# A change to a kernel

A Trainium2 kernel in raw Bass. Each change is traced through the code before it is run; then its result is given, and at the end why.

## The inputs

From the reference program:

~~~python
D_MODEL = 1024
BATCH = 1
SEQ = 256
DEPTH = 2
CHUNK = 64
WINDOW = 128
N_HEADS = 16
N_KV_HEADS = 4
HEAD_DIM = 64
GQA_GROUP = N_HEADS // N_KV_HEADS
ATTN_WIDTH = N_HEADS * HEAD_DIM
KV_WIDTH = N_KV_HEADS * HEAD_DIM
CONV_CH = 1024
CONV_WIDTH = 31
SC_CH = 1024
SC_WIDTH = 3
N_BRANCH = 3
FFN_HIDDEN = int(math.ceil(8 * D_MODEL / 3 / 256)) * 256
PLE_DIM = 256
N_BUCKETS = 32
MAX_DISTANCE = 128
EPS = 1e-6
NEG_INF = -1e30
IN_SPLITS = [ATTN_WIDTH, KV_WIDTH, KV_WIDTH, 2 * CONV_CH, SC_CH, SC_CH, SC_CH, N_BRANCH * D_MODEL]
IN_COLS = sum(IN_SPLITS)
kernel_name = "hybrid_gated_swa_conformer_shortconv_trunk"
_drawn_inputs = setup_inputs
def setup_inputs(seed: int = 0) -> dict:
    key = jax.random.key(seed)
    ks = jax.random.split(key, 24)
    f32 = jnp.float32
    def nrm(k, shape, scale):
        return jax.random.normal(k, shape, f32) * scale
    def gain(k, shape):
        return 1.0 + 0.05 * jax.random.normal(k, shape, f32)
    L = DEPTH
    return {
        "x": jax.random.normal(ks[0], (BATCH, SEQ, D_MODEL), f32),
        "p": jax.random.normal(ks[1], (L, BATCH, SEQ, PLE_DIM), f32),
        "rel_table": nrm(ks[2], (N_BUCKETS, N_HEADS), 0.5),
        "norm_mix": gain(ks[3], (L, D_MODEL)),
        "w_in": nrm(ks[4], (L, D_MODEL, IN_COLS), D_MODEL ** -0.5),
        "attn_sinks": nrm(ks[5], (L, N_HEADS), 0.5),
        "w_attn_out": nrm(ks[6], (L, ATTN_WIDTH, D_MODEL), ATTN_WIDTH ** -0.5),
        "conv_dw": nrm(ks[7], (L, CONV_WIDTH, CONV_CH), CONV_WIDTH ** -0.5),
        "conv_dw_bias": nrm(ks[8], (L, CONV_CH), 0.02),
        "conv_ln_gain": gain(ks[9], (L, CONV_CH)),
        "conv_ln_bias": nrm(ks[10], (L, CONV_CH), 0.02),
        "w_conv_out": nrm(ks[11], (L, CONV_CH, D_MODEL), CONV_CH ** -0.5),
        "sc_conv": nrm(ks[12], (L, SC_WIDTH, SC_CH), SC_WIDTH ** -0.5),
        "w_sc_out": nrm(ks[13], (L, SC_CH, D_MODEL), SC_CH ** -0.5),
        "w_mix_out": nrm(ks[14], (L, D_MODEL, D_MODEL), D_MODEL ** -0.5),
        "norm_ffn": gain(ks[15], (L, D_MODEL)),
        "w_ffn_gate": nrm(ks[16], (L, D_MODEL, FFN_HIDDEN), D_MODEL ** -0.5),
        "w_ffn_up": nrm(ks[17], (L, D_MODEL, FFN_HIDDEN), D_MODEL ** -0.5),
        "w_ffn_down": nrm(ks[18], (L, FFN_HIDDEN, D_MODEL), FFN_HIDDEN ** -0.5),
        "w_ple": nrm(ks[19], (L, PLE_DIM, D_MODEL), PLE_DIM ** -0.5),
        "norm_ple": gain(ks[20], (L, D_MODEL)),
        "w_ple_gate": nrm(ks[21], (L, D_MODEL, D_MODEL), D_MODEL ** -0.5),
        "norm_final": gain(ks[22], (D_MODEL,)),
    }
def setup_inputs(seed=0):
    import zlib
    import numpy as np
    out = dict(_drawn_inputs(seed))
    spreads = {}
    factors = {'attn_sinks': 8.0, 'conv_dw_bias': 3.298, 'conv_ln_bias': 7.046, 'norm_ple': 5.539}
    for name, (base, spread) in spreads.items():
        noise = np.random.default_rng([zlib.crc32(name.encode()), seed]).standard_normal(out[name].shape)
        drawn = base * np.exp(spread * noise) if base else spread * noise
        out[name] = __import__('jax').numpy.asarray(drawn.astype(out[name].dtype))
    for name, factor in factors.items():
        out[name] = (out[name] * factor).astype(out[name].dtype)
    return out
~~~

## The kernel

This version passes the check below. Parts that the changes do not touch are left out, as marked.

~~~python
from contextlib import ExitStack
import numpy as np
import concourse.bass as bass
from concourse import mybir
F32 = mybir.dt.float32
F32R = mybir.dt.float32r
ACT = mybir.ActivationFunctionType
ALU = mybir.AluOpType
AX_X = mybir.AxisListType.X
P = 128
D_MODEL = 1024
SEQ = 256
DEPTH = 2
CHUNK = 64
N_HEADS = 16
N_KV_HEADS = 4
HEAD_DIM = 64
CONV_WIDTH = 31
# ... lines 19 to 24 left out
NEG_INF = -1e30
DT = D_MODEL // P
FT = FFN_HIDDEN // P
PT = PLE_DIM // P
QT = N_HEADS * HEAD_DIM // P
KT = N_KV_HEADS * HEAD_DIM // P
TB = SEQ // P
CPAD = CONV_WIDTH - 1
# ... lines 33 to 39 left out
SECTIONS = [("cglu", 2 * DT, DT), ("qkv", 2 * KT + QT, DT), ("sc", 3 * DT, DT), ("attn_out", 2 * DT, DT),
            ("sc_out", 2 * DT, DT), ("conv_out", 2 * DT, DT), ("mix_out", DT, DT), ("ffn_a", 2 * FA, DT),
            ("down_a", DT, FA), ("ffn_b", 2 * FB, DT), ("down_b", DT, FB), ("ple", DT, PT), ("ple_gate", DT, DT)]
S0, C0, AFTER = {}, {}, []
# ... lines 44 to 55 left out
G_NEXT = CONV_W + CONV_WIDTH * DT
NPRM = G_NEXT + DT
UNITS = 2
REL = 2 * SEQ // 2 + CHUNK
KEYS = P + CHUNK
# ... lines 61 to 63 left out
POOL_ADDS = CONV_WIDTH - 1
POOL_STEPS = len(POOL_CONV) * POOL_ADDS
PRODUCTS = len(POOL_CONV) * CONV_WIDTH
PROD_RING = 4
CGLU_TAPS, QKV_TAPS, ATTN_TAPS = 5, 5, 4
CGLU_PRODUCTS, QKV_PRODUCTS, SC_PRODUCTS = 4, 4, 6
def _tap_order():
    order, done = [], [0] * DT
    for chunk in range(DT + (2 * KT + QT) // 2):
        for _ in range(CGLU_TAPS if chunk < DT else QKV_TAPS):
            left = [t for t in EARLY_CONV if t <= chunk and done[t] < CONV_WIDTH]
# ... lines 75 to 80 left out
    assert all(done[t] == CONV_WIDTH for t in EARLY_CONV)
    return in_cglu, order + [(t, k) for k in range(CONV_WIDTH) for t in LATE_CONV]
CGLU_DONE, DVE_TAPS = _tap_order()
EARLY_TAPS = CONV_WIDTH * len(EARLY_CONV)
# ... lines 85 to 87 left out
def build(nc, x, p, wstream, prm, gain, sink_rows, table, onehot, ident, out):
    ctx = ExitStack()
    with ctx:
# ... lines 91 to 120 left out
        kk = sb("kk", [P, KT, SEQ])
        vv = part
        v_tok = sb("v_tok", [P, TB, KT * P])
        bias = sb("bias", [P, N_HEADS, KEYS])
# ... lines 125 to 133 left out
        prms = sb("prms", [P, DEPTH, NPRM])
        gain0 = sb("gain0", [P, DT])
        sinks = sb("sinks", [P, DEPTH, QT * 2 * TB])
# ... lines 137 to 155 left out
        rel_stored = sem("rel_stored")
        bias_in = sem("bias_in")
        bias_ready = sem("bias_ready")
# ... lines 159 to 224 left out
        ple_added = sem("ple_added")
# ... lines 226 to 235 left out
        def _(sp):
# ... lines 237 to 243 left out
            with sp.Fori(1, DEPTH * CHUNKS // RAW_RING) as i:
# ... lines 245 to 252 left out
        def _(pe):
# ... lines 254 to 302 left out
                pe.wait_ge(sqsum_ready, q + 1)
                nc.tensor.matmul(psum[4][:, 0:SEQ], ones[:, :], sqsum[:, :], start=True, stop=False)
                for e in range(2):
                    pe.wait_ge(sq_ready, 2 * q + e + 1)
                    mm = nc.tensor.matmul(psum[4][:, 0:SEQ], ones[:, :], sq_last[e], start=False, stop=e == 1)
                mm.then_inc(ms_ready, 1)
            pe.wait_ge(tab_in, 32)
            nc.tensor.matmul(psum[5][0:N_HEADS, 0:REL], tab[:, :], hot, start=True, stop=True).then_inc(rel_made, 1)
# ... lines 311 to 317 stand in the diff
                          ready=scaled_ready(L * 3) if s == 2 * UNITS else None)
                for s in range(2 * KT + QT):
                    strip(L, S0["qkv"] + s, BPC * C0["qkv"] + DT * s, h_src, DT)
                def v_transpose():
                    for b in range(TB):
                        for t in range(KT):
                            if b == 0:
                                wait_read(pe, L, S0["qkv"] + KT + t, (S0["qkv"] + KT + t) % BANKS)
                            mm = nc.tensor.transpose(psum[6][:, b * KT * P + t * P:b * KT * P + (t + 1) * P],
                                                     vv[:, t, b * P:(b + 1) * P], idt[:, :])
                    mm.then_inc(vt_done, 1)
                def scores(t):
                    s = S0["qkv"] + 2 * KT + t
                    wait_read(pe, L, s, s % BANKS)
                    for e in range(2):
                        rows = slice(e * HEAD_DIM, (e + 1) * HEAD_DIM)
                        if t > 0:
                            pe.wait_ge(s_added, L * 2 * QT + 2 * (t - 1) + e + 1)
                        nc.tensor.matmul(psum[4 + e][:, 0:P], qm[rows, t, 0:P], kk[rows, t // 4, 0:P],
                                         start=True, stop=True)
                        nc.tensor.matmul(psum[4 + e][:, P:P + KEYS], qm[rows, t, P:SEQ], kk[rows, t // 4, CHUNK:SEQ],
                                         start=True, stop=True).then_inc(s_done, 1)
                def probs_transpose(t):
                    for e in range(2):
                        pe.wait_ge(probs_scaled, L * 2 * QT + 2 * t + e + 1)
                        if e == 0 and t > 0:
                            pe.wait_ge(attn_lo, L * QT + t)
# ... lines 345 to 350 left out
                def weigh_values(t):
                    g = 2 * (t // 4)
                    pe.wait_ge(pt_copied, L * 2 * QT + 2 * t + 2)
# ... lines 354 to 362 left out
                for j in range(C0["attn_out"] - C0["sc"]):
                    if 0 <= j - 2 < QT:
                        weigh_values(j - 2)
                    if j < QT:
                        scores(j)
                    strip(L, S0["sc"] + 2 * j, BPC * (C0["sc"] + j), h_src, DT)
                    strip(L, S0["sc"] + 2 * j + 1, BPC * (C0["sc"] + j) + DT, h_src, DT,
                          amid=(lambda: probs_transpose(j - 1)) if 0 <= j - 1 < QT else None)
# ... lines 371 to 378 left out
                with pe.Fori(0, 2) as i:
                    branch("attn_out", i, (act_hi, act_lo, 0), tiles_ready(attn_lo, L * QT))
# ... lines 381 to 388 left out
                with pe.Fori(0, 2) as i:
# ... lines 390 to 393 left out
                plain("mix_out", DT, DT, (act_hi, act_lo, DT), tiles_ready(mix_lo, L * DT))
# ... lines 395 to 405 left out
                with pe.Fori(1, FA // RING) as i:
# ... lines 407 to 409 left out
                with pe.Fori(0, FB // RING) as i:
# ... lines 411 to 413 left out
                    ffn_chunk("ffn_b", j)
                plain("down_b", DT, FB, (act_hi, act_lo, 0), tiles_ready(ffn_lo, L * FT + FA))
                pe.wait_ge(p_lo, L + 1)
                for m in range(DT):
                    if m == PLE_AHEAD:
                        mean_square(L * 3 + 2)
                    strip(L, S0["ple"] + m, BPC * C0["ple"] + m * PT, (act_hi, act_lo, FA), PT)
# ... lines 421 to 427 stand in the diff
        def _(act):
            act.dma_start(gain0[:, :], gain).then_inc(gain_in, 16)
            act.dma_start(tab[:, :], table).then_inc(tab_in, 16)
            act.dma_start(hot, onehot).then_inc(tab_in, 16)
            act.dma_start(idt[:, :], ident).then_inc(idt_in, 16)
            act.dma_start(sinks[:, :, :], sink_rows).then_inc(sinks_in, 16)
            def copy(o, i, **kw):
# ... lines 435 to 444 left out
            def square_last(ready, before=None):
                if before is None:
                    load_root_table()
                for e in range(2):
                    ready(DT - 2 + e)
                    if before is not None:
                        before(DT - 2 + e)
                    nc.scalar.activation(sq_last[e], xs[:, DT - 2 + e, :], ACT.Square).then_inc(sq_ready, 1)
            def root(q):
                act.wait_ge(ms_ready, q + 1)
                nc.scalar.activation(rstd[:, :], psum[4][:, 0:SEQ], ACT.Sqrt, bias=eps[:, :]).then_inc(std_ready, 1)
# ... lines 456 to 468 left out
            for k in range(2):
                half = slice(k * BPC * P // 2, (k + 1) * BPC * P // 2)
                act.wait_ge(raw_loaded[0] if k else half_loaded, 16)
                copy(w_hi[:, 0, half], w_raw[:, 0, half]).then_inc(hi_ready if k else half_ready, 1)
            for k in range(2):
                half = slice(k * DT // 2, (k + 1) * DT // 2)
                nc.scalar.activation(qm[:, half, :], xs[:, half, :], ACT.Square).then_inc(sq0_ready, 1)
# ... lines 476 to 485 stand in the diff
                    else:
                        round_chunk(L, c + RING, 2 * RING * i + AFTER[c], dn=(RING // RAW_RING) * i)
                def activate(u, s, func, partner, ds=0):
                    bank = s % BANKS
                    act.wait_ge(strip_done, L * STRIPS + 4 * ds + s + 1)
                    if partner is not None:
                        act.wait_ge(bank_read[partner % BANKS], L * USES + ds + partner // BANKS + 2)
                    nc.scalar.activation(gated[:, u % 2, :], psum[bank][:, 0:SEQ], func).then_inc(bank_read[bank], 1)
                made = [0]
                def added(n):
                    b, k = divmod(n, CONV_WIDTH)
                    return L * POOL_STEPS + b * POOL_ADDS + max(k, 1)
                def conv_products(upto):
                    for n in range(made[0], min(upto, PRODUCTS)):
                        b, k = divmod(n, CONV_WIDTH)
                        t = POOL_CONV[b]
                        if k == 0:
# ... lines 503 to 509 stand in the diff
                        made[0] = n + 1
                def raw_activate(u, s, func):
                    wait_read(act, L, s, s % BANKS)
                    nc.scalar.activation(gated[:, u % 2, :], gated[:, u % 2, :], func).then_inc(gate_done, 1)
                root(L * 3)
                raw_activate(0, 0, ACT.Sigmoid)
                round_h(L * 3)
                round_chunk(L, RING - 1)
                for t in range(DT):
                    if t >= UNITS:
                        activate(t, 2 * t, ACT.Sigmoid, 2 * (t - 2) + 1)
                    elif t > 0:
                        raw_activate(t, 2 * t, ACT.Sigmoid)
# ... lines 523 to 529 stand in the diff
                    dst = kk[:, s, :] if s < KT else vv[:, s - KT, :] if s < 2 * KT else qm[:, s - 2 * KT, :]
                    copy(dst, psum[g % BANKS][:, 0:SEQ], scale=1.0 if s < 2 * KT else HEAD_DIM ** -0.5
                         ).then_inc(bank_read[g % BANKS], 1)
                    if s % 2:
                        after_chunk(C0["qkv"] + s // 2 - 1)
                        conv_products(before_qkv + QKV_PRODUCTS * (s // 2 + 1))
                act.wait_ge(vt_done, L + 1)
                copy(v_tok[:, :, :], psum[6][:, 0:TB * KT * P].rearrange("p (b f) -> p b f", b=TB)).then_inc(vtok_ready, 1)
                def exponentials(t):
                    r = t % 2
                    act.wait_ge(sm_ready, L * QT + t + 1)
                    nc.scalar.activation(sden[:, r, :, :], ssk[:, r, :, :], ACT.Exp)
                    for e in range(2):
                        for b in range(TB):
                            cols = slice(0, P) if b == 0 else slice(P + CHUNK, P + SEQ)
                            last = nc.scalar.activation(probs[:, r, e, cols], probs[:, r, e, cols], ACT.Exp,
                                                        bias=snm[:, r, b, e:e + 1], accum_out=ssum[:, r, b, e:e + 1])
                        last.then_inc(exp_done, 1)
                def copy_probs(t):
                    for e in range(2):
                        act.wait_ge(pt_done, L * 2 * QT + 2 * t + e + 1)
                        if t > 0:
                            act.wait_ge(pv_done, L * QT + t)
                        copy(probs_t[:, e, :], psum[6 + e][:, 0:P + SEQ]).then_inc(pt_copied, 1)
                def round_attn(t):
                    act.wait_ge(pv_done, L * QT + t + 1)
                    copy(act_hi[:, t, :], psum[6][:, 0:SEQ]).then_inc(attn_hi, 1)
                def round_sc(t):
                    g = S0["sc"] + 3 * t + 2
                    wait_read(act, L, g, g % BANKS)
                    copy(act_hi[:, DT + t, :], prod[:, t % 2, :]).then_inc(sc_hi, 1)
                for j in range(C0["attn_out"] - C0["sc"]):
# ... lines 562 to 567 stand in the diff
                    for s in (2 * j, 2 * j + 1):
                        t, kind = s // 3, s % 3
                        if kind == 0:
# ... lines 571 to 578 stand in the diff
                def branch_gates(name, u0, j, partner, chunk=True):
                    activate(u0 + j, S0[name] + 2 * j, ACT.Sigmoid, partner)
                    if chunk:
                        after_chunk(C0[name] + j - 1)
                def dev_squares(t):
                    act.wait_ge(dev_ready, L * DT + t + 1)
                    if t >= 2:
                        act.wait_ge(csum_step, L * 2 * (DT - 1) + DT - 1 + max(1, t - 2))
# ... lines 587 to 593 stand in the diff
                def round_conv(t):
                    act.wait_ge(csilu_ready, L * DT + t + 1)
                    copy(act_hi[:, t, :], cv[:, t, CPAD:]).then_inc(conv_hi, 1)
                for j in range(DT):
                    branch_gates("attn_out", 2 * DT, j,
                                 S0["attn_out"] + 2 * (j - 2) + 1 if j >= 2 else S0["sc"] + 3 * (DT - 2 + j) + 1)
                    conv_products(before_attn + -(-(PRODUCTS - before_attn) * (j + 1) // DT))
                for j in range(DT):
                    branch_gates("sc_out", 3 * DT, j, S0["sc_out"] + 2 * (j - 2) + 1, chunk=j < VAR_AT - 1 or j > VAR_AT)
                    if j == VAR_AT - 1:
                        load_root_table()
                        after_chunk(C0["sc_out"] + j - 1)
# ... lines 606 to 612 left out
                    if j == VAR_AT - 1:
                        act.wait_ge(cvar_done, L + 1)
                        nc.scalar.activation(rstd[:, :], psum[4][:, 0:SEQ], ACT.Sqrt, bias=eps[:, :]).then_inc(cstd_ready, 1)
                        after_chunk(C0["sc_out"] + VAR_AT - 1)
                        for t in range(DT):
                            conv_silu(t)
                    if j == VAR_AT:
                        for t in range(DT):
                            round_conv(t)
                for j in range(DT):
                    branch_gates("conv_out", 4 * DT, j, S0["conv_out"] + 2 * (j - 2) + 1)
                    act.wait_ge(mix_ready, L * DT + j + 1)
                    copy(act_hi[:, DT + j, :], qm[:, j, :]).then_inc(mix_hi, 1)
# ... lines 626 to 641 stand in the diff
                after_chunk(C0["mix_out"] + DT // 2 - 1)
                for j in range(1, UNITS):
                    raw_activate(5 * DT + j, S0["ffn_a"] + 2 * j, ACT.Silu)
                wait_strip(act, L, S0["ffn_a"] + 2 * UNITS - 1)
                for j in range(UNITS):
                    s = S0["ffn_a"] + 2 * j + 1
                    wait_read(act, L, s, s % BANKS)
                    act.nop(nofuse=True)
                    copy(act_hi[:, j, :], prod[:, j % 2, :]).then_inc(ffn_hi, 1)
                    if j > 0:
                        after_chunk(C0["ffn_a"] + j - 1)
                def ffn_unit(name, f0, j, i=0, chunk=True):
# ... lines 654 to 656 left out
                    if chunk:
                        after_chunk(C0[name] + j - 1, i)
                    bank = (s + 1) % BANKS
                    act.wait_ge(bank_read[bank], L * USES + ds + (s + 1) // BANKS + 2)
                    act.nop(nofuse=True)
# ... lines 662 to 664 left out
                with act.Fori(1, FA // RING) as i:
                    for j in range(RING):
                        ffn_unit("ffn_a", 0, j, i)
                for j in range(-1, DT * FA // BPC - 1):
                    after_chunk(C0["down_a"] + j)
                with act.Fori(0, FB // RING) as i:
# ... lines 671 to 676 left out
                for c in range(-1, DT * FB // BPC - 1):
                    after_chunk(C0["down_b"] + c)
                square_last(strip_added("down_b"))
# ... lines 680 to 686 left out
                after_chunk(C0["down_b"] + DT * FB // BPC - 1)
                after_chunk(C0["ple"])
                for t in range(DT):
                    s = S0["ple_gate"] + t
                    wait_strip(act, L, s)
                    if t >= 4:
                        act.wait_ge(ple_prod, L * DT + t - 3)
                    nc.scalar.activation(ple_gates[t % 4], psum[s % BANKS][:, 0:SEQ], ACT.Sigmoid
                                         ).then_inc(bank_read[s % BANKS], 1)
                    if t % 2 == 0 and t > 0:
# ... lines 697 to 710 stand in the diff
            for b in range(BANKS):
                nc.vector.memset(psum[b][:, 0:1], 0.0).then_inc(bank_read[b], 1)
            nc.vector.memset(ones[:, :], 1.0 / D_MODEL).then_inc(consts_set, 1)
            nc.vector.memset(eps[:, :], EPS).then_inc(consts_set, 1)
            nc.vector.memset(cv[:, :, 0:CPAD], 0.0)
            nc.vector.memset(z[:, :, 0:SPAD], 0.0)
            nc.vector.memset(probs[:, :, :, P:P + CHUNK], 0.0).then_inc(dve_set, 1)
            def low_chunk(L, n, after=None, dn=0):
# ... lines 719 to 760 left out
            nc.vector.tensor_tensor(qm[:, 0:2, :], qm[:, 0:2, :], qm[:, 2:4, :], ALU.add).then_inc(sq0_added, 1)
            dve.wait_ge(sq0_added, 1)
            nc.vector.tensor_tensor(sqsum[:, :], qm[:, 0, :], qm[:, 1, :], ALU.add).then_inc(sqsum_ready, 1)
            dve.wait_ge(sq0_ready, 2)
            for e in range(2):
                nc.vector.tensor_tensor(sq_last[e], qm[:, 4 + e, :], qm[:, 6 + e, :], ALU.add).then_inc(sq_ready, 1)
            low_chunk(0, 1)
            low_chunk(0, 2)
# ... lines 769 to 775 stand in the diff
                                            ALU.mult).then_inc(bank_read[s % BANKS], 1)
                def raw_product(o, u, s, n):
                    dve.wait_ge(gate_done, L * 2 * UNITS + n + 1)
                    nc.vector.tensor_tensor(gated[:, u % 2, :], gated[:, u % 2, :], rstd[:, :],
                                            ALU.mult).then_inc(gate_scaled, 1)
                    dve.wait_ge(gate_scaled, L * 2 * UNITS + n + 1)
                    wait_strip(dve, L, s)
                    nc.vector.tensor_tensor(o, psum[s % BANKS][:, 0:SEQ], gated[:, u % 2, :],
                                            ALU.mult).then_inc(bank_read[s % BANKS], 1)
                inverse(L * 3)
                raw_gate(0, 0)
                normalise_tiles(L * 3, L, G_MIX, range(0, DT // 2))
                raw_product(cv[:, 0, CPAD:], 0, 1, 0)
                normalise_tiles(L * 3, L, G_MIX, range(DT // 2, DT))
                raw_gate(1, 2)
                low_chunk(L, RING - 1)
# ... lines 792 to 798 stand in the diff
                    else:
                        low_chunk(L, c + RING, 2 * RING * i + AFTER[c], dn=RING * i)
                def gate_product(o, u, s, ds=0):
                    dve.wait_ge(strip_done, L * STRIPS + 4 * ds + s + 1)
                    dve.wait_ge(bank_read[(s - 1) % BANKS], L * USES + ds + (s - 1) // BANKS + 2)
                    nc.vector.tensor_tensor(o, psum[s % BANKS][:, 0:SEQ], gated[:, u % 2, :],
                                            ALU.mult).then_inc(bank_read[s % BANKS], 1)
                at = [0]
                def tap_count(t, k):
                    return L * len(DVE_TAPS) + DVE_TAPS.index((t, k)) + 1
                def taps(upto):
                    for a in range(at[0], upto):
                        t, k = DVE_TAPS[a]
                        w = prms[:, L, CONV_W + t * CONV_WIDTH + k:CONV_W + t * CONV_WIDTH + k + 1]
# ... lines 813 to 817 left out
                        else:
                            dve.wait_ge(conv_step, tap_count(t, k - 1))
                            o = cacc[t] if k < CONV_WIDTH - 1 else cv[:, t, CPAD:]
# ... lines 821 to 824 left out
                for t in range(DT):
                    if t >= UNITS:
                        gate_product(cv[:, t, CPAD:], t, 2 * t + 1)
                    if t > 0:
                        after_chunk(t - 1)
                    taps(min(CGLU_TAPS * t, CGLU_DONE) if t < DT - 1 else CGLU_DONE)
                for j in range((2 * KT + QT) // 2):
                    taps(min(CGLU_DONE + QKV_TAPS * (j + 1), EARLY_TAPS))
                    after_chunk(C0["qkv"] + j - 1)
                def softmax(t):
                    r = t % 2
                    for e in range(2):
                        head = 2 * t + e
# ... lines 838 to 844 stand in the diff
                                                       bias[:, head, :], 1.0, NEG_INF, ALU.add, ALU.max,
                                                       smx[:, r, 1, e:e + 1]).then_inc(s_added, 1)
                    ns = sinks[:, L, t * 2 * TB:(t + 1) * 2 * TB]
                    dve.wait_ge(s_added, L * 2 * QT + 2 * t + 2)
                    flat = [a[:, r, :, :].rearrange("p b e -> p (b e)") for a in (smx, snm, ssk)]
                    nc.vector.tensor_tensor(flat[0], flat[0], ns, ALU.max).then_inc(snm_ready, 1)
                    dve.wait_ge(snm_ready, (L * QT + t) * 2 + 1)
                    nc.vector.tensor_scalar(flat[1], flat[0], -1.0, None, ALU.mult).then_inc(snm_ready, 1)
                    nc.vector.tensor_tensor(flat[2], ns, flat[0], ALU.subtract).then_inc(sm_ready, 1)
                def denominators(t):
                    r = t % 2
                    dve.wait_ge(exp_done, L * 2 * QT + 2 * t + 2)
                    nc.vector.tensor_tensor(srec[:, r, :, :], sden[:, r, :, :], ssum[:, r, :, :], ALU.add).then_inc(den_ready, 1)
                    dve.wait_ge(den_ready, L * QT + t + 1)
                    nc.vector.reciprocal(smx[:, r, :, :], srec[:, r, :, :]).then_inc(rec_ready, 1)
                def scale_probs(t):
                    r = t % 2
                    dve.wait_ge(rec_ready, L * QT + t + 1)
                    for e in range(2):
                        for b in range(TB):
                            cols = slice(0, P) if b == 0 else slice(P + CHUNK, P + SEQ)
                            last = nc.vector.tensor_scalar(probs[:, r, e, cols], probs[:, r, e, cols], smx[:, r, b, e:e + 1],
                                                           None, ALU.mult)
                        last.then_inc(probs_scaled, 1)
                def low_attn(t):
                    dve.wait_ge(attn_hi, L * QT + t + 1)
                    low(act_lo[:, t, :], psum[6][:, 0:SEQ], act_hi[:, t, :], attn_lo)
                def zstep(t, k):
                    return (L * DT + t) * SC_WIDTH + k + 1
                def short_conv(t, k):
                    w = prms[:, L, SC_W + t * SC_WIDTH + k:SC_W + t * SC_WIDTH + k + 1]
                    src = z[:, t % 2, k:k + SEQ]
                    if k == 0:
                        s = S0["sc"] + 3 * t + 1
                        wait_read(dve, L, s, s % BANKS)
                        if t >= 2:
                            wait_read(dve, L, s - 5, (s - 5) % BANKS)
                        nc.vector.tensor_scalar(zacc[:, t % 2, :], src, w, None, ALU.mult).then_inc(zacc_step, 1)
                    else:
                        dve.wait_ge(zacc_step, zstep(t, k - 1))
                        nc.vector.scalar_tensor_tensor(out=zacc[:, t % 2, :], in0=src, scalar=w, in1=zacc[:, t % 2, :],
                                                       op0=ALU.mult, op1=ALU.add).then_inc(zacc_step, 1)
# ... lines 887 to 903 stand in the diff
                            if t >= 1:
                                low_sc(t - 1)
                            gate_product(z[:, t % 2, SPAD:], DT + t, S0["sc"] + s)
                            for k in range(SC_WIDTH):
                                short_conv(t, k)
                        if kind == 2:
                            g = S0["sc"] + s
                            wait_strip(dve, L, g)
                            dve.wait_ge(zacc_step, zstep(t, SC_WIDTH - 1))
                            if t >= 2:
# ... lines 914 to 919 stand in the diff
                    after_chunk(C0["attn_out"] + j - 1)
                    taps(min(EARLY_TAPS + ATTN_TAPS * (j + 1), len(DVE_TAPS)))
                for j in range(DT):
                    gate_product(part[:, j % 2, :], 3 * DT + j, S0["sc_out"] + 2 * j + 1)
                    wait_read(dve, L, S0["sc_out"] + 2 * j + 1, (S0["sc_out"] + 2 * j + 1) % BANKS)
                    nc.vector.tensor_tensor(qm[:, j, :], qm[:, j, :], part[:, j % 2, :], ALU.add).then_inc(mix_added, 1)
                    if j < VAR_AT - 1 or j > VAR_AT:
                        after_chunk(C0["sc_out"] + j - 1)
# ... lines 928 to 931 left out
                    if j == VAR_AT - 1:
# ... lines 933 to 937 left out
                        after_chunk(C0["sc_out"] + VAR_AT - 2)
                        after_chunk(C0["sc_out"] + VAR_AT - 1)
# ... lines 940 to 943 left out
                for j in range(DT):
# ... lines 945 to 951 left out
                    after_chunk(C0["conv_out"] + j - 1)
                def add_strip(name, t):
                    s = S0[name] + t
                    wait_strip(dve, L, s)
                    nc.vector.tensor_tensor(xs[:, t, :], psum[s % BANKS][:, 0:SEQ], xs[:, t, :],
                                            ALU.add).then_inc(bank_read[s % BANKS], 1)
                def ffn_gain(t):
                    return prms[:, L, G_FFN + t:G_FFN + t + 1]
                after_chunk(C0["mix_out"] - 1)
                for t in range(DT):
# ... lines 962 to 970 stand in the diff
                normalise_tiles(L * 3 + 1, L, G_FFN, range(0, DT // 2))
                raw_product(prod[:, 0, :], u, s + 1, UNITS)
                normalise_tiles(L * 3 + 1, L, G_FFN, range(DT // 2, DT))
                raw_gate(u + 1, s + 2)
                after_chunk(C0["mix_out"] + DT // 2 - 1)
                raw_product(prod[:, 1, :], u + 1, s + 3, UNITS + 1)
                for j in range(UNITS):
                    dve.wait_ge(ffn_hi, L * FT + j + 1)
                    low(act_lo[:, j, :], prod[:, j % 2, :], act_hi[:, j, :], ffn_lo)
                    if j > 0:
                        after_chunk(C0["ffn_a"] + j - 1)
                    dve.wait_ge(ffn_lo, L * FT + j + 1)
                def ffn_unit(name, f0, j, i=0, chunk=True):
# ... lines 984 to 988 left out
                    if chunk:
                        after_chunk(C0[name] + j - 1, i)
# ... lines 991 to 993 left out
                dve.nop(nofuse=True)
                with dve.Fori(1, FA // RING) as i:
# ... lines 996 to 998 left out
                for t in range(DT):
                    add_strip("down_a", t)
                    while done < DT * FA // BPC - 1 and AFTER[C0["down_a"] + done] <= S0["down_a"] + t + 1:
                        after_chunk(C0["down_a"] + done)
                        done += 1
                with dve.Fori(0, FB // RING) as i:
# ... lines 1005 to 1011 left out
                for t in range(DT):
                    add_strip("down_b", t)
                    while done < DT * FB // BPC - 2 and AFTER[C0["down_b"] + done] <= S0["down_b"] + t + 1:
                        after_chunk(C0["down_b"] + done)
                        done += 1
                after_chunk(C0["down_b"] + done)
                norm(L * 3 + 2, L, G_PLE)
                after_chunk(C0["down_b"] + done + 1)
                after_chunk(C0["ple"])
                def next_gain(t):
                    return prms[:, L, G_NEXT + t:G_NEXT + t + 1]
                for t in range(DT):
                    s = S0["ple_gate"] + t
                    wait_read(dve, L, s, s % BANKS)
                    nc.vector.tensor_tensor(qm[:, t, :], qm[:, t, :], ple_gates[t % 4], ALU.mult).then_inc(ple_prod, 1)
                    if t % 2 or t == DT - 2:
                        for u in (t - 1, t) if t < DT - 2 else (t,):
                            dve.wait_ge(ple_prod, L * DT + u + 1)
                            nc.vector.tensor_tensor(xs[:, u, :], xs[:, u, :], qm[:, u, :], ALU.add).then_inc(ple_added, 1)
                    if t % 2 and t > 1:
# ... lines 1032 to 1042 stand in the diff
                                               op0=ALU.mult, op1=ALU.mult).then_inc(out_ready, 1)
        @block.gpsimd
        def _(pool):
            def sum_squares(q, ready):
                base = (q - 1) * (2 * DT - 6)
                for t in range(DT - 2):
                    ready(t)
                    if t > 0:
                        pool.wait_ge(sqsum_step, base + 2 * t - 1)
                    o = sq[:, 0, :] if t else sqsum[:, :]
                    nc.gpsimd.tensor_tensor(o, xs[:, t, :], xs[:, t, :], ALU.mult).then_inc(sqsum_step, 1)
                    if t > 0:
                        pool.wait_ge(sqsum_step, base + 2 * t)
                        nc.gpsimd.tensor_tensor(sqsum[:, :], sqsum[:, :], sq[:, 0, :], ALU.add
                                                ).then_inc(sqsum_step if t < DT - 3 else sqsum_ready, 1)
            pool.wait_ge(rel_copied, 1)
            pool.dma_start(rel_dram, rel_bias).then_inc(rel_stored, 16)
# ... lines 1060 to 1084 stand in the diff
                        pool.wait_ge(conv_step, L * len(DVE_TAPS) + EARLY_TAPS)
                    if t == LATE_CONV[0]:
                        pool.wait_ge(conv_step, (L + 1) * len(DVE_TAPS))
                    if n:
                        pool.wait_ge(csum_step, L * 2 * (DT - 1) + n)
                    a = sqsum[:, :] if n else cv[:, POOL_CONV[0], CPAD:]
                    nc.gpsimd.tensor_tensor(sqsum[:, :], a, cv[:, t, CPAD:], ALU.add).then_inc(csum_step, 1)
                for t in range(DT):
# ... lines 1093 to 1098 left out
                s = S0["sc"] + 3 * DT - 1
                wait_read(pool, L, s, s % BANKS)
                pool.nop(nofuse=True)
# ... lines 1102 to 1104 left out
                sum_squares(L * 3 + 1, strip_added("mix_out"))
                sum_squares(L * 3 + 2, strip_added("down_b"))
                sum_squares(L * 3 + 3, lambda t: pool.wait_ge(ple_added, L * DT + t + 1))
def _bucket_one_hot():
    rel = np.arange(REL) - (P - 1) - CHUNK
# ... lines 1110 to 1115 left out
def _head_order():
    group = N_HEADS // N_KV_HEADS
    return [group * (2 * (t // group) + e) + t % group for t in range(QT) for e in range(2)]
def _feature_order():
    return np.concatenate([np.arange(h * HEAD_DIM, (h + 1) * HEAD_DIM) for h in _head_order()])
def _weight_stream(a):
# ... lines 1122 to 1126 left out
    for l in range(DEPTH):
# ... lines 1128 to 1136 left out
        strips += [cols(k, t) for t in range(KT)] + [cols(v, t) for t in range(KT)]
        strips += [win[l][:, head_cols[t * P:(t + 1) * P]] for t in range(QT)]
# ... lines 1139 to 1155 left out
def _parameters(a):
    layers = []
    for l in range(DEPTH):
# ... lines 1159 to 1161 left out
        cols.append(_tiles(a["norm_mix"][l + 1] if l + 1 < DEPTH else a["norm_final"]))
        layers.append(np.concatenate(cols, axis=1))
    return np.stack(layers, axis=1)
def kernel(**inputs):
# ... lines 1166 to 1169 left out
    sink = a["attn_sinks"][:, heads].reshape(DEPTH, QT, 1, 2)
    arrays = {
        "x": a["x"].reshape(SEQ, DT, P).transpose(2, 1, 0),
        "p": a["p"].reshape(DEPTH, SEQ, PT, P).transpose(3, 0, 2, 1),
# ... lines 1174 to 1176 left out
        "sinks": np.broadcast_to(np.broadcast_to(sink, (DEPTH, QT, TB, 2)).reshape(1, DEPTH, QT * TB * 2),
                                 (P, DEPTH, QT * TB * 2)),
# ... lines 1179 to 1193 left out
~~~

## The check

Each version is built for the chip and then run in the instruction-level simulator with its race detector on. The run must end, and the outputs must be finite and agree with the reference within bounds. A version can fail by a data race, a semaphore race, a deadlock, NaN or inf, wrong values, a read of memory that it has not written, or a refusal by the build. The simulator fills memory that was never written with NaN and refuses most reads of bytes that still belong to an earlier tile.

## Change 1, to the kernel above

~~~diff
--- before.py
+++ after.py
@@ -311,7 +311,7 @@
             pe.wait_ge(consts_set, 1)
             pe.wait_ge(idt_in, 16)
             strip(0, 0, 0, u_src, DT, ready=unscaled_ready(0), half=True)
-            with pe.Fori(0, DEPTH) as L:
+            for L in range(DEPTH):
                 mean_square(L * 3)
                 for s in range(1, 2 * DT):
                     strip(L, s, DT * s, u_src if s < 2 * UNITS else h_src, DT,
@@ -421,7 +421,7 @@
                 strip_quad(L, S0["ple_gate"], BPC * C0["ple_gate"], 2)
                 for m in range(4, DT):
                     strip(L, S0["ple_gate"] + m, BPC * C0["ple_gate"] + DT * m, h_src, DT)
-                with pe.If(L < DEPTH - 1):
+                if L < DEPTH - 1:
                     strip(L, STRIPS, BPC * CHUNKS, u_src, DT, ready=unscaled_ready(L * 2 + 2))
             mean_square(3 * DEPTH)
         @block.scalar
@@ -476,10 +476,10 @@
             round_chunk(0, 1)
             round_chunk(0, 2)
             act.wait_ge(prm_in, 16)
-            with act.Fori(0, DEPTH) as L:
+            for L in range(DEPTH):
                 def after_chunk(c, i=0):
                     if c + RING >= CHUNKS:
-                        with act.If(L < DEPTH - 1):
+                        if L < DEPTH - 1:
                             round_chunk(L, c + RING, AFTER[c])
                     elif isinstance(i, int):
                         round_chunk(L, c + RING, AFTER[c])
@@ -503,7 +503,6 @@
                             wait_read(act, L, 2 * t + 1, (2 * t + 1) % BANKS)
                         if n >= PROD_RING:
                             act.wait_ge(pool_step, added(n - PROD_RING))
-                        act.nop(nofuse=True)
                         w = CONV_W + t * CONV_WIDTH + k
                         copy(cprod[:, n % PROD_RING, :], cv[:, t, k:k + SEQ], scale=prms[:, L, w:w + 1],
                              **(dict(bias=prms[:, L, CONV_B + t:CONV_B + t + 1]) if k == 0 else {})).then_inc(prod_ready, 1)
@@ -523,7 +522,8 @@
                     if t > 0:
                         after_chunk(t - 1)
                         conv_products(CGLU_PRODUCTS * t)
-                before_qkv, before_sc = CGLU_PRODUCTS * (DT - 1), CGLU_PRODUCTS * (DT - 1) + QKV_PRODUCTS * (KT + QT // 2)
+                before_qkv = CGLU_PRODUCTS * (DT - 1)
+                before_sc = before_qkv + QKV_PRODUCTS * (KT + QT // 2)
                 for s in range(2 * KT + QT):
                     g = S0["qkv"] + s
                     wait_strip(act, L, g)
@@ -562,6 +562,8 @@
                     if 0 <= j - 2 < QT:
                         round_attn(j - 2)
                     after_chunk(C0["sc"] + j - 1)
+                    if j < QT:
+                        exponentials(j)
                     if 0 <= j - 1 < QT:
                         copy_probs(j - 1)
                     conv_products(before_sc + SC_PRODUCTS * j + SC_PRODUCTS // 2)
@@ -571,8 +573,6 @@
                             activate(DT + t, S0["sc"] + s, ACT.Identity, S0["sc"] + s - 5 if t >= 2 else 2 * (DT - 2 + t) + 1)
                         if kind == 1 and t >= 1:
                             round_sc(t - 1)
-                    if j < QT:
-                        exponentials(j)
                     conv_products(before_sc + SC_PRODUCTS * (j + 1))
                 before_attn = before_sc + SC_PRODUCTS * (C0["attn_out"] - C0["sc"])
                 round_sc(DT - 1)
@@ -587,7 +587,6 @@
                     nc.scalar.activation(sq[:, t % 2, :], cv[:, t, CPAD:], ACT.Square).then_inc(csq_ready, 1)
                 def conv_silu(t):
                     act.wait_ge(cz_ready, L * DT + t + 1)
-                    act.nop(nofuse=True)
                     nc.scalar.activation(cv[:, t, CPAD:], cv[:, t, CPAD:], ACT.Silu,
                                          scale=prms[:, L, LN_G + t:LN_G + t + 1],
                                          bias=prms[:, L, LN_B + t:LN_B + t + 1]).then_inc(csilu_ready, 1)
@@ -626,16 +625,16 @@
                 def strip_added(name):
                     return lambda t: wait_read(act, L, S0[name] + t, (S0[name] + t) % BANKS)
                 def unscaled_high(t, col):
-                    act.nop(nofuse=True)
                     copy(act_hi[:, t, :], xs[:, t, :], scale=prms[:, L, col + t:col + t + 1]).then_inc(uhi_ready, 1)
                 load_root_table()
                 after_chunk(C0["mix_out"] - 1)
                 for t in range(DT - 2):
                     strip_added("mix_out")(t)
                     unscaled_high(t, G_FFN)
-                    if t % 2:
+                    if t % 2 and t < DT - 3:
                         after_chunk(C0["mix_out"] + t // 2)
                 square_last(strip_added("mix_out"), before=lambda t: unscaled_high(t, G_FFN))
+                after_chunk(C0["mix_out"] + DT // 2 - 2)
                 root(L * 3 + 1)
                 raw_activate(5 * DT, S0["ffn_a"], ACT.Silu)
                 round_h(L * 3 + 1)
@@ -697,14 +696,15 @@
                         for u in (t - 2, t - 1):
                             act.wait_ge(ple_added, L * DT + u + 1)
                             unscaled_high(u, G_NEXT)
-                    if t in (3, 5, 7):
-                        after_chunk(C0["ple_gate"] + t // 2 - 1)
+                    if t == 3:
+                        after_chunk(C0["ple_gate"])
                 def next_high(t):
-                    act.nop(nofuse=True)
-                    with act.If(L < DEPTH - 1):
+                    if L < DEPTH - 1:
                         unscaled_high(t, G_NEXT)
+                square_last(lambda t: act.wait_ge(ple_added, L * DT + t + 1), before=next_high)
+                for c in (1, 2):
+                    after_chunk(C0["ple_gate"] + c)
                 load_root_table()
-                square_last(lambda t: act.wait_ge(ple_added, L * DT + t + 1), before=next_high)
             root(3 * DEPTH)
         @block.vector
         def _(dve):
@@ -769,7 +769,7 @@
             dve.wait_ge(prm_in, 16)
             dve.wait_ge(sinks_in, 16)
             dve.wait_ge(dve_set, 1)
-            with dve.Fori(0, DEPTH) as L:
+            for L in range(DEPTH):
                 def raw_gate(u, s):
                     wait_strip(dve, L, s)
                     nc.vector.tensor_tensor(gated[:, u % 2, :], psum[s % BANKS][:, 0:SEQ], rstd[:, :],
@@ -792,7 +792,7 @@
                 raw_product(cv[:, 1, CPAD:], 1, 3, 1)
                 def after_chunk(c, i=0):
                     if c + RING >= CHUNKS:
-                        with dve.If(L < DEPTH - 1):
+                        if L < DEPTH - 1:
                             low_chunk(L, c + RING, AFTER[c])
                     elif isinstance(i, int):
                         low_chunk(L, c + RING, AFTER[c])
@@ -838,7 +838,6 @@
                         dve.wait_ge(s_done, L * 2 * QT + head + 1)
                         if t >= 2:
                             dve.wait_ge(pt_done, L * 2 * QT + head - 3)
-                        dve.nop(nofuse=True)
                         nc.vector.tensor_tensor_reduce(probs[:, r, e, 0:P], psum[4 + e][:, 0:P], bias[:, head, CHUNK:KEYS],
                                                        1.0, NEG_INF, ALU.add, ALU.max, smx[:, r, 0, e:e + 1])
                         nc.vector.tensor_tensor_reduce(probs[:, r, e, P + CHUNK:P + SEQ], psum[4 + e][:, P:P + KEYS],
@@ -887,17 +886,7 @@
                 def low_sc(t):
                     dve.wait_ge(sc_hi, L * DT + t + 1)
                     low(act_lo[:, DT + t, :], prod[:, t % 2, :], act_hi[:, DT + t, :], sc_lo)
-                for j in range(C0["attn_out"] - C0["sc"]):
-                    if j == 0:
-                        dve.wait_ge(bias_ready, 2)
-                    if 0 <= j - 1 < QT:
-                        denominators(j - 1)
-                        scale_probs(j - 1)
-                    if 0 <= j - 2 < QT:
-                        low_attn(j - 2)
-                    if j < QT:
-                        softmax(j)
-                    after_chunk(C0["sc"] + j - 1)
+                def branch_strips(j):
                     for s in (2 * j, 2 * j + 1):
                         t, kind = s // 3, s % 3
                         if kind == 1:
@@ -914,6 +903,20 @@
                                 dve.wait_ge(sc_lo, L * DT + t - 1)
                             nc.vector.tensor_tensor(prod[:, t % 2, :], psum[g % BANKS][:, 0:SEQ], zacc[:, t % 2, :],
                                                     ALU.mult).then_inc(bank_read[g % BANKS], 1)
+                for j in range(C0["attn_out"] - C0["sc"]):
+                    if j == 0:
+                        dve.wait_ge(bias_ready, 2)
+                    if 0 <= j - 1 < QT:
+                        denominators(j - 1)
+                        scale_probs(j - 1)
+                    if j < QT:
+                        softmax(j)
+                    if 0 <= j - 2 < QT:
+                        low_attn(j - 2)
+                    if j > 0:
+                        branch_strips(j - 1)
+                    after_chunk(C0["sc"] + j - 1)
+                branch_strips(C0["attn_out"] - C0["sc"] - 1)
                 low_sc(DT - 1)
                 for j in range(DT):
                     gate_product(qm[:, j, :], 2 * DT + j, S0["attn_out"] + 2 * j + 1)
@@ -962,9 +965,10 @@
                     add_strip("mix_out", t)
                     if t > 0:
                         unscaled_low(L * 2 + 1, t - 1, ffn_gain(t - 1))
-                    if t % 2 and t < DT - 2:
+                    if t % 2 and t < DT - 3:
                         after_chunk(C0["mix_out"] + t // 2)
                 unscaled_low(L * 2 + 1, DT - 1, ffn_gain(DT - 1))
+                after_chunk(C0["mix_out"] + DT // 2 - 2)
                 inverse(L * 3 + 1)
                 u, s = 5 * DT, S0["ffn_a"]
                 raw_gate(u, s)
@@ -1032,11 +1036,13 @@
                         for u in (t - 3, t - 2):
                             unscaled_low(L * 2 + 2, u, next_gain(u))
                     if t == DT - 1:
-                        with dve.If(L < DEPTH - 1):
+                        if L < DEPTH - 1:
                             for u in (t - 1, t):
                                 unscaled_low(L * 2 + 2, u, next_gain(u))
-                    if t in (3, 5, 7):
-                        after_chunk(C0["ple_gate"] + t // 2 - 1)
+                    if t == 3:
+                        after_chunk(C0["ple_gate"])
+                for c in (1, 2):
+                    after_chunk(C0["ple_gate"] + c)
             inverse(3 * DEPTH)
             for t in range(DT):
                 nc.vector.scalar_tensor_tensor(out=xs[:, t, :], in0=xs[:, t, :], scalar=prms[:, DEPTH - 1, G_NEXT + t:G_NEXT + t + 1], in1=rstd[:, :],
@@ -1060,25 +1066,31 @@
             pool.wait_ge(rel_stored, 16)
             pool.dma_start(rel_rows, bass.AP(tensor=rel_dram.tensor, offset=0, ap=[[REL, N_HEADS], [0, P], [1, REL]])
                            ).then_inc(rel_stored, 16)
-            pool.wait_ge(rel_stored, 32)
             skewed = bass.AP(tensor=rel_rows.tensor, offset=P - 1, ap=[[REL - 1, P], [P * REL, N_HEADS], [1, KEYS]])
-            pool.dma_start(bias[:, :, :], skewed).then_inc(bias_in, 16)
-            pool.wait_ge(bias_in, 16)
-            nc.gpsimd.memset(bias[0:CHUNK, :, P:KEYS], NEG_INF).then_inc(bias_ready, 1)
-            pool.wait_ge(bias_ready, 1)
-            nc.gpsimd.memset(bias[CHUNK:P, :, 0:CHUNK], NEG_INF).then_inc(bias_ready, 1)
-            pool.wait_ge(bias_ready, 2)
+            def load_bias():
+                pool.wait_ge(rel_stored, 32)
+                pool.dma_start(bias[:, :, :], skewed).then_inc(bias_in, 16)
+            def mask_bias():
+                pool.wait_ge(bias_in, 16)
+                nc.gpsimd.memset(bias[0:CHUNK, :, P:KEYS], NEG_INF).then_inc(bias_ready, 1)
+                pool.wait_ge(bias_ready, 1)
+                nc.gpsimd.memset(bias[CHUNK:P, :, 0:CHUNK], NEG_INF).then_inc(bias_ready, 1)
+                pool.wait_ge(bias_ready, 2)
             pool.wait_ge(dve_set, 1)
-            with pool.Fori(0, DEPTH) as L:
+            for L in range(DEPTH):
                 for b, t in enumerate(POOL_CONV):
                     for k in range(1, CONV_WIDTH):
                         n = b * CONV_WIDTH + k
+                        if L == b == 0 and k == CONV_WIDTH // 2:
+                            load_bias()
                         pool.wait_ge(prod_ready, L * PRODUCTS + n + 1)
                         if n > 1:
                             pool.wait_ge(pool_step, L * POOL_STEPS + b * POOL_ADDS + k - 1)
                         a = cprod[:, (n - 1) % PROD_RING, :] if k == 1 else pacc[:, :]
                         o = pacc[:, :] if k < POOL_ADDS else cv[:, t, CPAD:]
                         nc.gpsimd.tensor_tensor(o, a, cprod[:, n % PROD_RING, :], ALU.add).then_inc(pool_step, 1)
+                    if L == b == 0:
+                        mask_bias()
                 pool.wait_ge(pool_step, (L + 1) * POOL_STEPS)
                 for n, t in enumerate(POOL_CONV[1:] + EARLY_CONV + LATE_CONV):
                     if t == EARLY_CONV[0]:
~~~

### Trace

1. Hunks in order.
 - PE, ACT, DVE and Pool: `Fori(0, DEPTH)` becomes a Python loop, and `If(L < DEPTH - 1)` becomes a Python `if`.
 - Some `nop(nofuse=True)` lines go: `conv_products`, `conv_silu`, `unscaled_high`, `next_high` and DVE `softmax`.
 - `before_qkv` and `before_sc` are split over two lines.
 - ACT `exponentials(j)` moves ahead of `copy_probs(j-1)` (sm_ready, exp_done, probs, ssum, sden).
 - `mix_out`: the chunk step for +2 moves after the tile loop on ACT and DVE.
 - `ple_gate`: chunk steps 1 and 2 move to the end on ACT and DVE. On ACT, `load_root_table` follows `square_last`.
 - DVE `sc`: `branch_strips` lags one trip, and `softmax` precedes `low_attn` (zacc, prod, gated, banks 0 to 3).
 - Pool: the bias load and masks move inside the first convolution tile (rel_stored, bias_in, bias_ready).

2. Unrolling. L takes 0 and 1, and every threshold such as `L * QT + t + 1` becomes an integer with the same value. `made = [0]` and `at = [0]` are set inside the loop body, so each layer restarts them. At L = 1 the strip at `STRIPS` and the wrap chunks drop out on PE, ACT and DVE together, as the runtime `If` did. The inner `Fori` blocks keep their own index i.

3. Removed nops. Does any of them carry the only ordering? Each deleted line is a bare nop with no semaphore increment. The adjacent `wait_ge` lines (`pool_step` in `conv_products`, `cz_ready` in `conv_silu`, `pt_done` in `softmax`) remain. The Trainium skill's PSUM page warns that a nop is no completion signal, so no data dependency was lawfully resting on them. The scale and bias slices they preceded are now static.

4. Pool bias. Constants: CONV_WIDTH is 31, and `load_bias` fires at L = 0, b = 0, k = 15. It waits `rel_stored` 32, reached after the two earlier DMAs of 16 each, the second issued only after 16. `mask_bias` runs after k = 30, waits `bias_in` 16, and chains its two memsets through `bias_ready` 1 and 2. DVE still waits `bias_ready` 2 at j = 0. The GPSIMD page's warning about Q7 cores not being ordered is met by these waits.

5. Can Pool reach that point before DVE and ACT block? Products needed are n = 0 to 30. ACT makes CGLU_PRODUCTS * 7 = 28 by the end of cglu, and KT + QT // 2 = 6 qkv pairs add 24, giving `before_sc` = 52. So all 31 are issued before `exponentials(0)`. Their `pool_step` waits need only Pool adds. Those adds wait on products and on `load_bias`, which depends on DMAs alone. No circle forms. At L = 1 the guard skips both helpers and `bias_ready` stays at 2.

6. Attention at j = 0. PE issues scores(0), then its strips. DVE runs softmax(0), raising sm_ready to 1. ACT runs exponentials(0) and then the activation of strip 0. DVE does not touch strips 0 and 1 until j = 1. PE strips 2 and 3 use other banks, assuming four strip banks: psum 4 to 7 are taken by other work.

7. Middle trip, j = 5.
 - ACT: round_attn(3), the chunk step, exponentials(5), copy_probs(4), strips 10 and 11.
 - DVE: denominators(4), scale_probs(4), softmax(5), low_attn(3), branch_strips(4), the chunk step.
 - PE: weigh_values(3), scores(5), strip 10, then strip 11 with probs_transpose(4).
 Does the early exponentials(5) block something it needs? It needs sm_ready 6, hence softmax(5), hence scores(5) and exp_done from trip 4. scores(5) needs s_added of tile 4 and follows weigh_values(3), whose `pt_copied` came from copy_probs(3) on ACT trip 4. All precede the wait.

8. Then copy_probs(4) needs probs_transpose(4) in PE strip 11. That needs probs_scaled of tile 4 (start of DVE trip 5) and attn_lo of tile 3 (low_attn(3), after softmax(5)). low_attn needs attn_hi of tile 3, which ACT issued before exponentials(5). Strip 11 reuses the bank of strip 7, which is branch_strips(3) in DVE trip 4. The chain resolves.

9. The lag against round_sc. Strip 10 is kind 1 of t = 3, so ACT runs round_sc(2), which waits for DVE's read of strip 8. Strip 8 is in branch_strips(4), DVE trip 5, behind softmax(5) and low_attn(3) only; both are met. Inside it, kind 2 at t = 2 waits sc_lo 1, from low_sc(0) in an earlier strip group. Strip 7, kind 1 of t = 2, called low_sc(1), whose sc_hi came from ACT trip 3. No wait points forward.

10. Buffer reuse under the lag. gated: activate for t = 3 (strip 9) waits partner strip 4, a DVE read of an earlier trip. prod: kind 2 waits sc_lo, which follows ACT's copy through sc_hi. probs: softmax(5) waits pt_done of tile 3. snm and ssum of tile 3 were released by exp_done before denominators(3). psum[6] still has attn_lo between low_attn and the next transpose.

11. Last trips. The trip count is 12, since 24 strips go two at a time. DVE trip 11 does branch_strips(10), then branch_strips(11) after the loop covers strips 22 and 23, then low_sc(7). ACT's round_sc(7) after its loop waits strip 23, so sc_hi arrives. weigh_values and low_attn end at j = 9. Every strip is read once.

12. mix_out chunks. ACT and DVE formerly stepped 0, 1, 2 at t = 1, 3, 5. Now t < 5 gives 0 and 1, then `DT // 2 - 2` = 2, and 3 stays where it was. Order and count match on both engines. DVE's step follows unscaled_low(7), which needs ACT's high tile 7 inside square_last, before ACT's own step.

13. ple_gate. Step 0 stays at t = 3; steps 1 and 2 follow on both engines, before the next layer's `root` and `inverse`. With RING 4, step 0 supplies chunk CHUNKS, the only one PE's strip `STRIPS` needs, and steps 1 and 2 supply the next layer's chunks 1 and 2. square_last waits ple_added up to 8, which DVE raises without awaiting those chunks. Moving load_root_table leaves it before root. The bodies of round_chunk and load_root_table are left out.

14. Weighing. No wait lacks a producer and no new access lacks an order. The riskiest is DVE's late strip reading, closed by PE's bank waits falling one trip later and by `wait_read` in round_sc. The riskiest new write is the masks, closed by `dve.wait_ge(bias_ready, 2)`. The forecast is a pass, with residual doubt in the unprinted helpers.

Verdict before the run: it passes the check (chance of passing: 88 in 100).

### Result

The version passed the check. It also gave the right result on a Trainium2 chip.

## Why change 1 passed

A near version deadlocked:

~~~text
DeadlockException: Deadlock detected!
simulate(): machine quiescent with 33 timeline(s) still parked — deadlock:
  core 0 I-11669: parked on SemWait { wait: SyncWait { sync_type: semaphore, id: 113, ant_name: Some("bias_ready"), wait_mode: sem_ge_imm, wait_value: Some(2), wait_reg: None }, receive_overhead_ns: 11 }
  core 0 I-14439: parked on SemWait { wait: SyncWait { sync_type: semaphore, id: 161, ant_name: Some("prod_ready"), wait_mode: sem_ge_imm, wait_value: Some(53), wait_reg: None }, receive_overhead_ns: 8 }
[cut]
~~~

From that version to this one:

~~~diff
--- before.py
+++ after.py
@@ -1082,4 +1082,6 @@
                     for k in range(1, CONV_WIDTH):
                         n = b * CONV_WIDTH + k
+                        if L == b == 0 and k == CONV_WIDTH // 2:
+                            load_bias()
                         pool.wait_ge(prod_ready, L * PRODUCTS + n + 1)
                         if n > 1:
@@ -1088,6 +1090,6 @@
                         o = pacc[:, :] if k < POOL_ADDS else cv[:, t, CPAD:]
                         nc.gpsimd.tensor_tensor(o, a, cprod[:, n % PROD_RING, :], ALU.add).then_inc(pool_step, 1)
-                    if L == 0 and b < 2:
-                        (load_bias, mask_bias)[b]()
+                    if L == b == 0:
+                        mask_bias()
                 pool.wait_ge(pool_step, (L + 1) * POOL_STEPS)
                 for n, t in enumerate(POOL_CONV[1:] + EARLY_CONV + LATE_CONV):
~~~

The easiest place to break was the mask's position in Pool's queue. On ACT, `exponentials(0)` now runs before `conv_products(before_sc + ...)`. So ACT has made only `before_sc` = 28 + 24 = 52 products (n = 0 to 51) when it waits for `sm_ready`. DVE raises that only after `dve.wait_ge(bias_ready, 2)`. Pool's two `bias_ready` increments must therefore need at most 52 products.

Here `if L == b == 0:` with `mask_bias()` follows n = 30, so 31 products suffice. The load goes out at k = 15 of the same tile.

The near version chose `(load_bias, mask_bias)[b]()`, putting the mask after b = 1, k = 30, that is n = 61 and `prod_ready` 62. Its message shows a wait on `prod_ready` 53, which is Pool's n = 52 (b = 1, k = 21), exactly one beyond ACT's 52. The other shown wait, `bias_ready` 2, is likely DVE at j = 0; the message names no engine, and ACT's wait is likely in the cut part. The circle is Pool on ACT, ACT on DVE, DVE on Pool.

The deciding rule comes from the code: each engine's list is in order, and a wait needs an increment reachable without it. The chip run of this version was correct; a chip run of the near version is not run.

The trace in hindsight. The forecast was right, and step 5 decided it: 28 + 24 = 52 products against the 31 that the mask needs.

Step 9, "behind softmax(5) and low_attn(3) only", is false: `denominators(4)` and `scale_probs(4)` also come first in that DVE trip; their `exp_done` comes from ACT trip 4, so the close holds. Step 10, "snm and ssum of tile 3 were released by exp_done", is false for `ssum`: `denominators(3)` reads it after that wait, and `sm_ready` 6 orders the next write.

Step 6 assumes four strip banks and step 13 RING 4; both values are left out, as are the helper bodies step 13 names. The pass settles the residual doubt about those helpers for the simulated run.

To carry over. When a setup step moves into a producer-consumer loop and another engine's wait moves ahead of its production, count the items made before that wait against the items the setup step must consume first.
